# A change to a kernel

A Trainium2 kernel in Tile for eight cores. Each change is traced through the code before it is run; then its result is given, and at the end why.

## The inputs

From the reference program:

~~~python
D_MODEL = 2048
BATCH = 1
SEQ = 256
DEPTH = 2
CHUNK = 64
N_MIXERS = 2
N_LAYERS_A = (DEPTH + 1) // 2
N_LAYERS_B = DEPTH // 2
HEAD_DIM = 64
N_Q_HEADS = D_MODEL // HEAD_DIM
N_KV_HEADS = max(4, N_Q_HEADS // 8)
GQA_GROUP = N_Q_HEADS // N_KV_HEADS
WINDOW = 128
WIN_CHUNKS = WINDOW // CHUNK
QKV_WIDTH = (N_Q_HEADS + 2 * N_KV_HEADS) * HEAD_DIM
SGU_CHUNK = 128
SGU_WIDTH = D_MODEL
SGU_GROUPS = 16
SGU_GROUP_DIM = SGU_WIDTH // SGU_GROUPS
D_FF = -(-8 * D_MODEL // (3 * 256)) * 256
N_MOD = 6
EPS = 1e-6
NEG_INF = -1e30
kernel_name = "hybrid_swa_sink_gmlp_adaln_trunk"
_drawn_inputs = setup_float32
def setup_float32(seed: int = 0) -> dict:
    key = jax.random.key(0)
    ks = jax.random.split(key, 20)
    f32 = jnp.float32
    D = D_MODEL
    T = SGU_CHUNK
    nrm = lambda k, shape, s: jax.random.normal(k, shape, f32) * s
    return {
        "x": nrm(ks[0], (BATCH, SEQ, D), 1.0),
        "c": nrm(ks[1], (BATCH, D), 1.0),
        "w_ada": nrm(ks[2], (DEPTH, D, N_MOD * D), 0.5 * D ** -0.5),
        "b_ada": nrm(ks[3], (DEPTH, N_MOD * D), 0.02),
        "attn_w_qkv": nrm(ks[4], (N_LAYERS_A, D, QKV_WIDTH), D ** -0.5),
        "attn_q_gain": 1.0 + nrm(ks[5], (N_LAYERS_A, HEAD_DIM), 0.05),
        "attn_k_gain": 1.0 + nrm(ks[6], (N_LAYERS_A, HEAD_DIM), 0.05),
        "attn_sinks": nrm(ks[7], (N_LAYERS_A, N_Q_HEADS), 0.5),
        "attn_w_o": nrm(ks[8], (N_LAYERS_A, N_Q_HEADS * HEAD_DIM, D), (N_Q_HEADS * HEAD_DIM) ** -0.5),
        "sgu_w_in": nrm(ks[9], (N_LAYERS_B, D, 2 * SGU_WIDTH), D ** -0.5),
        "sgu_v_gain": 1.0 + nrm(ks[10], (N_LAYERS_B, SGU_WIDTH), 0.05),
        "sgu_w_s": nrm(ks[11], (N_LAYERS_B, SGU_GROUPS, T, T), T ** -0.5),
        "sgu_b_s": 1.0 + nrm(ks[12], (N_LAYERS_B, SGU_GROUPS, T), 0.05),
        "sgu_w_out": nrm(ks[13], (N_LAYERS_B, SGU_WIDTH, D), SGU_WIDTH ** -0.5),
        "ffn_w_gate": nrm(ks[14], (DEPTH, D, D_FF), D ** -0.5),
        "ffn_w_up": nrm(ks[15], (DEPTH, D, D_FF), D ** -0.5),
        "ffn_w_down": nrm(ks[16], (DEPTH, D_FF, D), D_FF ** -0.5),
    }
def setup_float32(seed=0):
    import zlib
    import numpy as np
    out = dict(_drawn_inputs(seed))
    spreads = {}
    factors = {'attn_q_gain': 8.0,
     'attn_k_gain': 8.0,
     'attn_sinks': 8.0,
     'sgu_v_gain': 6.197,
     'sgu_b_s': 5.385}
    for name, (base, spread) in spreads.items():
        noise = np.random.default_rng([zlib.crc32(name.encode()), seed]).standard_normal(out[name].shape)
        drawn = base * np.exp(spread * noise) if base else spread * noise
        out[name] = __import__('jax').numpy.asarray(drawn.astype(out[name].dtype))
    for name, factor in factors.items():
        out[name] = (out[name] * factor).astype(out[name].dtype)
    return out
def setup_inputs():
    return {k: jnp.asarray(v).astype(jnp.bfloat16) for k, v in setup_float32(0).items()}
~~~

## The kernel

This version passes the check below.

~~~python
import numpy as np
from concourse import mybir, bass
from concourse.masks import make_identity
R8 = ("core_a", "core_b", "hbm")
G = [list(range(8))]
BF = mybir.dt.bfloat16
F32 = mybir.dt.float32
AF = mybir.ActivationFunctionType
OP = mybir.AluOpType
AX = mybir.AxisListType
EPS = 1e-6
NEG = -1e30
def input_shard_spec():
    return {
        "x": (None, None, R8),
        "attn_sinks": (None, R8),
        "attn_w_o": (None, None, R8),
        "sgu_v_gain": (None, R8),
        "sgu_w_s": (None, R8, None, None),
        "sgu_b_s": (None, R8, None),
        "sgu_w_out": (None, None, R8),
        "ffn_w_gate": (None, None, R8),
        "ffn_w_up": (None, None, R8),
        "ffn_w_down": (None, R8, None),
    }
def _tables():
    p = np.arange(128)
    q = (p % 64)[:, None].astype(np.float64)
    c = np.arange(128)[None, :]
    d1 = np.abs(q + 64 - c)
    d2 = np.where(c < 64, np.abs(q - c), np.abs(q + 64 - (c - 64)))
    dist = np.concatenate([d1, d2], axis=1).astype(np.float32)
    cols = np.arange(16)[None, :]
    head = 4 * (cols // 2) + 2 * (cols % 2) + (p // 64)[:, None]
    slopes = (-(2.0 ** (-8.0 * (head + 1) / 32))).astype(np.float32)
    return dist, slopes
def kernel(tc, ins, outs):
    nc = tc.nc
    out = outs[0]
    x = ins["x"]
    dist_np, slopes_np = _tables()
    dist_d = nc.inline_tensor(dist_np, name="dist_tab")
    slope_d = nc.inline_tensor(slopes_np, name="slope_tab")
    pools = []
    def pool(*a, **k):
        cm = tc.tile_pool(*a, **k)
        p = cm.__enter__()
        pools.append(cm)
        return p
    cst = pool(name="cst", bufs=1)
    act = pool(name="act", bufs=1)
    wk = pool(name="wk", bufs=2)
    wts = pool(name="wts", bufs=1)
    ps = pool(name="ps", bufs=8, space=bass.MemoryType.PSUM)
    def bank(dtype=F32, name="bank"):
        n = 512 if dtype == F32 else 1024
        return ps.tile([128, n], dtype, tag="bank", name=name)
    ctx = tc.manual_schedule(engines={mybir.EngineType.SP, mybir.EngineType.PE, mybir.EngineType.Activation})
    ctx.__enter__()
    c_sb = cst.tile([16, 128], BF, name="c_sb")
    nc.scalar.dma_start(out=c_sb[:], in_=ins["c"][0, :].rearrange("(k p) -> k p", p=128))
    xo = cst.tile([128, 2, 256], BF, name="xo")
    nc.sync.dma_start(out=xo[:], in_=x[0, :, :].rearrange("(h p) f -> p h f", p=128))
    nc.scalar.preload_act_table_set("silu_and_others")
    ident = cst.tile([128, 128], BF, name="ident")
    make_identity(nc, ident[:])
    pid = nc.sync.partition_id()
    last = []
    def wdma(o, i):
        d = nc.sync.dma_start(out=o, in_=i)
        last.append(d)
        K = 3
        if len(last) > K:
            tc.add_manual_dep(
                d.ins, last[-1 - K].ins.name,
                mybir.DependencyInfo(mybir.DependencyClass.Sync, mybir.DependencyReason.DATA),
                reason="bounded load backlog",
            )
        return d
    def w8(name):
        return wts.tile([128, 16, 256], BF, tag="w8", bufs=6, name=name)
    def big(name):
        return act.tile([128, 16, 128], BF, tag="big", bufs=2, name=name)
    def big8(name):
        return act.tile([128, 8, 260], BF, tag="gat", bufs=4, name=name)
    def load_half(t, c0, n, src, parts=2):
        kk = 16 // parts
        for q in range(parts):
            wdma(t[:, kk * q:kk * q + kk, c0:c0 + n], src[128 * kk * q:128 * kk * (q + 1), :].rearrange("(k p) f -> p k f", p=128))
    wada = {}
    def load_ada(l, m):
        t = w8(f"ada{l}{m}")
        load_half(t, 0, 256, ins["w_ada"][l, :, bass.ds(pid * 256 + m * 2048, 256)])
        wada[l, m] = t
    ba_rows = cst.tile([24, 128], BF, name="ba_rows")
    load_ada(0, 1)
    for l in range(2):
        nc.sync.dma_start(
            out=ba_rows[12 * l:12 * l + 12, :],
            in_=ins["b_ada"][l, :].rearrange("(m r f) -> r m f", m=6, r=8)[bass.ds(pid, 1)].rearrange("o m (t p) -> (o m) t p", p=128),
        )
    load_ada(0, 0)
    wq = w8("wq")
    wkv = w8("wkv")
    wq_src = ins["attn_w_qkv"][0]
    load_half(wq, 0, 256, wq_src[:, bass.ds(pid * 256, 256)])
    kvh = pid // 2
    for cdst, base in ((0, 2048), (64, 2048), (128, 2304)):
        load_half(wkv, cdst, 64, wq_src[:, bass.ds(kvh * 64 + base, 64)], 1)
    wo = w8("wo")
    load_half(wo, 0, 256, ins["attn_w_o"][0, :, :])
    load_ada(0, 2)
    load_ada(0, 4)
    load_ada(0, 3)
    slope = cst.tile([128, 2], F32, name="slope")
    nc.sync.dma_start(out=slope[:], in_=slope_d[:, bass.ds(pid * 2, 2)])
    dist = cst.tile([128, 256], F32, name="dist")
    nc.scalar.dma_start(out=dist[:], in_=dist_d[:, :])
    sink_b = cst.tile([128, 2], BF, name="sink_b")
    gains_b = cst.tile([128, 2], BF, name="gains_b")
    for hh in range(2):
        nc.gpsimd.dma_start(
            out=sink_b[64 * hh:64 * hh + 64, :],
            in_=ins["attn_sinks"][0:1, :].rearrange("o (t hh) -> o hh t", hh=2)[:, hh, :].to_broadcast([64, 2]),
        )
        nc.gpsimd.dma_start(out=gains_b[64 * hh:64 * hh + 64, 0:1], in_=ins["attn_q_gain"][0, :].rearrange("(d o) -> d o", o=1))
        nc.gpsimd.dma_start(out=gains_b[64 * hh:64 * hh + 64, 1:2], in_=ins["attn_k_gain"][0, :].rearrange("(d o) -> d o", o=1))
    vg_b = cst.tile([128, 2], BF, name="vg_b")
    nc.gpsimd.dma_start(out=vg_b[:], in_=ins["sgu_v_gain"][0, :].rearrange("(t p) -> p t", p=128))
    bs_b = cst.tile([128, 2, 128], BF, name="bs_b")
    nc.gpsimd.dma_start(out=bs_b[:], in_=ins["sgu_b_s"][0:1, :, :].to_broadcast([128, 2, 128]))
    ws_sb = cst.tile([128, 2, 128], BF, name="ws_sb")
    nc.gpsimd.dma_start(out=ws_sb[:], in_=ins["sgu_w_s"][0, :, :, :].rearrange("g t s -> t g s"))
    wd = wts.tile([128, 6, 2048], BF, name="wd")
    nc.gpsimd.memset(wd[0:64, 5, :], 0.0)
    ats = []
    for h in range(2):
        at = act.tile([128, 6, 128], BF, name=f"ffact{h}")
        nc.gpsimd.memset(at[0:64, 5, :], 0.0)
        ats.append(at)
    ffw = {}
    def load_a(l):
        a = wts.tile([128, 16, 768], BF, tag="fa", bufs=2, name=f"fa{l}")
        b = wts.tile([128, 16, 640], BF, tag="fb", bufs=1, name=f"fb{l}")
        load_half(a, 0, 448, ins["ffn_w_gate"][l, :, 0:448], 4)
        load_half(b, 0, 384, ins["ffn_w_up"][l, :, 0:384], 4)
        ffw[l] = (a, b)
    def load_bd(l):
        a, b = ffw[l]
        load_half(b, 384, 256, ins["ffn_w_gate"][l, :, 448:704], 2)
        load_half(a, 448, 320, ins["ffn_w_up"][l, :, 384:704], 4)
        d_s = ins["ffn_w_down"][l]
        for k, lo in enumerate((0, 128, 256, 448, 576)):
            wdma(wd[:, k, :], d_s[lo:lo + 128, :])
        wdma(wd[64:128, 5, :], d_s[384:448, :])
    load_a(0)
    load_bd(0)
    load_ada(0, 5)
    load_ada(1, 1)
    load_ada(1, 0)
    wsg = {}
    for part, base in ((1, 2048), (0, 0)):
        wsg[part] = w8(f"wsg{part}")
        load_half(wsg[part], 0, 256, ins["sgu_w_in"][0, :, bass.ds(pid * 256 + base, 256)])
    load_ada(1, 2)
    wout = w8("wout")
    load_half(wout, 0, 256, ins["sgu_w_out"][0, :, :])
    load_ada(1, 4)
    load_ada(1, 3)
    load_a(1)
    load_ada(1, 5)
    ones = cst.tile([128, 128], BF, name="ones")
    nc.gpsimd.memset(ones[:], 1.0)
    blk = cst.tile([128, 128], BF, name="blk")
    nc.gpsimd.memset(blk[:], 0.0)
    nc.gpsimd.memset(blk[0:64, 0:64], 1.0 / 64)
    nc.gpsimd.memset(blk[64:128, 64:128], 1.0 / 64)
    onesf = cst.tile([128, 128], F32, name="onesf")
    nc.gpsimd.memset(onesf[:], 1.0)
    mhalf = cst.tile([128, 1], F32, name="mhalf")
    nc.gpsimd.memset(mhalf[:], -0.5)
    epsb = cst.tile([128, 1], F32, name="epsb")
    nc.gpsimd.memset(epsb[:], EPS)
    c_act = cst.tile([16, 128], BF, name="c_act")
    nc.scalar.activation(out=c_act[:], in_=c_sb[:], func=AF.Silu)
    nc.scalar.preload_act_table_set("natural_log_exp_and_others")
    b0 = bank(BF, "cT_ps")
    nc.tensor.transpose(b0[:, 0:16], c_act[:], ident[0:16, 0:16])
    cT = cst.tile([128, 16], BF, name="cT")
    nc.vector.tensor_copy(out=cT[:], in_=b0[:, 0:16])
    b1 = bank(BF, "ba_ps")
    nc.tensor.transpose(b1[:, 0:24], ba_rows[:], ident[0:24, 0:24])
    baT = cst.tile([128, 24], F32, name="baT")
    nc.vector.tensor_copy(out=baT[:], in_=b1[:, 0:24])
    mod = {}
    def ada(l, m, dst=None):
        w = wada[l, m]
        acc = bank(name="ada_ps")
        for t in range(2):
            for k in range(16):
                nc.tensor.matmul(acc[:, t:t + 1], lhsT=w[:, k, 128 * t:128 * t + 128], rhs=cT[:, k:k + 1], start=(k == 0), stop=(k == 15))
        if dst is None:
            o = cst.tile([128, 2], F32, name=f"mod{l}{m}")[:]
        else:
            o = dst
        i = 2 * (6 * l + m)
        if m in (1, 4):
            nc.vector.scalar_tensor_tensor(out=o, in0=acc[:, 0:2], scalar=1.0, in1=baT[:, i:i + 2], op0=OP.add, op1=OP.add)
        else:
            nc.vector.tensor_tensor(out=o, in0=acc[:, 0:2], in1=baT[:, i:i + 2], op=OP.add)
        mod[l, m] = o
    resT = act.tile([128, 2, 2, 128], F32, name="resT")
    bk = bank(BF, "xo_ps")
    for h in range(2):
        for t in range(2):
            nc.tensor.transpose(bk[:, (2 * h + t) * 128:(2 * h + t) * 128 + 128], xo[:, h, 128 * t:128 * t + 128], ident[:])
    nc.vector.tensor_copy(out=resT[:].rearrange("p h t r -> p (h t r)"), in_=bk[:, 0:512])
    gk = cst.tile([128, 1], F32, name="gk")
    nc.vector.scalar_tensor_tensor(out=gk[:], in0=gains_b[:, 0:1], scalar=0.125, in1=gains_b[:, 1:2], op0=OP.mult, op1=OP.mult)
    sink = cst.tile([128, 2], F32, name="sink")
    nc.vector.tensor_copy(out=sink[:], in_=sink_b[:])
    kb = act.tile([128, 256], BF, name="kb")
    kmid = act.tile([128, 128], BF, name="kmid")
    vb = act.tile([128, 2, 64], BF, name="vb")
    vmid = act.tile([128, 64], BF, name="vmid")
    qn = [None, None]
    shq = cst.tile([128, 4], F32, name="shq")
    shv = cst.tile([128, 64], F32, name="shv")
    qacc = [None, None]
    vacc = [None, None]
    def qkv_mm(h, j):
        g = xg[h][0]
        n = 129 if h == 0 else 128
        if j == 0:
            qacc[h] = bank(name="qkv_ps")
        if j < 3:
            w = wq[:, :, 128 * j:128 * j + 128] if j < 2 else wkv[:, :, 0:128]
            for k in range(16):
                nc.tensor.matmul(qacc[h][:, 132 * j:132 * j + n], lhsT=w[:, k, :], rhs=xk(g, k, n), start=(k == 0), stop=(k == 15))
            return
        vacc[h] = bank(name="v_ps")
        for k in range(16):
            nc.tensor.matmul(vacc[h][:, 0:64], lhsT=xk(g, k, 128), rhs=wkv[:, k, 128:192], start=(k == 0), stop=(k == 15))
        if h == 0:
            for k in range(16):
                nc.tensor.matmul(vacc[h][:, 64:128], lhsT=g[:, k // 2, 130 * (k % 2) + 128:130 * (k % 2) + 129].to_broadcast([128, 128]), rhs=wkv[:, k, 128:192], start=(k == 0), stop=(k == 15))
    def qk_norm(h):
        rsb, rsx = xg[h][1], xg[h][2]
        r = slice(128 * h, 128 * h + 128)
        a3 = qacc[h][:, 0:396].rearrange("p (j c) -> p j c", j=3)
        if h == 0:
            nc.vector.tensor_copy(out=shq[:, 0:3], in_=a3[:, :, 128])
            nc.vector.tensor_tensor(out=shq[:, 3:4], in0=shq[:, 2:3], in1=gk[:], op=OP.mult)
        tq = wk.tile([128, 3, 128], F32, name="tq")
        nc.vector.tensor_tensor(out=tq[:], in0=a3[:, :, 0:128], in1=rsb[:].unsqueeze(1).to_broadcast([128, 3, 128]), op=OP.mult)
        sq = wk.tile([128, 3, 128], BF, name="sq")
        for j in range(3):
            nc.scalar.activation(out=sq[:, j, :], in_=tq[:, j, :], func=AF.Square, bias=shq[:, j:j + 1])
        kg = wk.tile([128, 128], F32, name="kg")
        nc.vector.tensor_scalar(out=kg[:], in0=tq[:, 2, :], scalar1=gk[:], scalar2=shq[:, 3:4], op0=OP.mult, op1=OP.add)
        sp = bank(name="sqs_ps")
        nc.tensor.matmul(sp[:, 0:384], lhsT=blk[:], rhs=sq[:].rearrange("p j r -> p (j r)"), start=True, stop=True)
        rr = wk.tile([128, 3, 128], F32, name="rr", bufs=1)
        rf = rr[:].rearrange("p j r -> p (j r)")
        nc.scalar.activation(out=rf, in_=sp[:, 0:384], func=AF.Ln, bias=epsb[:])
        nc.scalar.activation(out=rf, in_=rf, func=AF.Exp, scale=-0.5)
        q = wk.tile([128, 2, 128], BF, name="qn")
        for j in range(2):
            nc.vector.scalar_tensor_tensor(out=q[:, j, :], in0=tq[:, j, :], scalar=shq[:, j:j + 1], in1=rr[:, j, :], op0=OP.add, op1=OP.mult)
        nc.vector.tensor_tensor(out=kb[:, r], in0=kg[:], in1=rr[:, 2, :], op=OP.mult)
        qn[h] = q
        if h == 0:
            nc.gpsimd.tensor_copy(out=kmid[:, 64:128], in_=kb[:, 64:128])
        else:
            nc.gpsimd.tensor_copy(out=kmid[:, 0:64], in_=kb[:, 128:192])
    def v_evac(h):
        rsx = xg[h][2]
        if h == 0:
            nc.vector.tensor_copy(out=shv[:], in_=vacc[h][:, 64:128])
        nc.vector.scalar_tensor_tensor(out=vb[:, h, :], in0=vacc[h][:, 0:64], scalar=rsx[:], in1=shv[:], op0=OP.mult, op1=OP.add)
        if h == 0:
            nc.gpsimd.tensor_copy(out=vmid[64:128, :], in_=vb[64:128, 0, :])
        else:
            nc.gpsimd.tensor_copy(out=vmid[0:64, :], in_=vb[0:64, 1, :])
    pns = [None, None]
    def attn_s(h):
        q = qn[h]
        sp = bank(name="s_ps")
        sb = wk.tile([128, 4, 128], F32, name="sb")
        keys = {0: kb[:, 0:64], 1: kb[:, 0:128], 2: kmid[:, :], 3: kb[:, 128:256]}
        for t in range(2):
            for nl in range(2):
                n = 2 * h + nl
                i = 2 * t + nl
                kk = keys[n]
                w = kk.shape[1]
                for hh in range(2):
                    pr = slice(64 * hh, 64 * hh + 64)
                    nc.tensor.matmul(sp[pr, 128 * i:128 * i + w], lhsT=q[pr, t, 64 * nl:64 * nl + 64], rhs=kk[pr, :], start=True, stop=True)
        for t in range(2):
            for nl in range(2):
                n = 2 * h + nl
                i = 2 * t + nl
                w = 64 if n == 0 else 128
                d0 = 128 if n in (0, 2) else 0
                if n == 0:
                    nc.gpsimd.memset(sb[:, i, 64:128], NEG)
                nc.vector.scalar_tensor_tensor(out=sb[:, i, 0:w], in0=dist[:, d0:d0 + w], scalar=slope[:, t:t + 1], in1=sp[:, 128 * i:128 * i + w], op0=OP.mult, op1=OP.add)
        mx = wk.tile([128, 4], F32, name="mx")
        nc.vector.reduce_max(out=mx[:], in_=sb[:], axis=AX.X)
        nm = wk.tile([128, 4], F32, name="nm")
        es = wk.tile([128, 4], F32, name="es")
        sm = wk.tile([128, 4], F32, name="sm")
        for t in range(2):
            nc.vector.tensor_scalar(out=nm[:, 2 * t:2 * t + 2], in0=mx[:, 2 * t:2 * t + 2], scalar1=sink[:, t:t + 1], scalar2=-1.0, op0=OP.max, op1=OP.mult)
        p = sb
        for i in range(4):
            nc.scalar.activation(out=p[:, i, :], in_=sb[:, i, :], func=AF.Exp, bias=nm[:, i:i + 1], accum_out=sm[:, i:i + 1])
        for t in range(2):
            nc.scalar.activation(out=es[:, 2 * t:2 * t + 2], in_=nm[:, 2 * t:2 * t + 2], func=AF.Exp, bias=sink[:, t:t + 1])
        nc.vector.tensor_tensor(out=sm[:], in0=sm[:], in1=es[:], op=OP.add)
        rc = wk.tile([128, 4], F32, name="rc")
        nc.vector.reciprocal(out=rc[:], in_=sm[:])
        pn = wk.tile([128, 4, 128], BF, name="pn", tag="h1k", bufs=4)
        for i in range(4):
            nc.vector.tensor_scalar(out=pn[:, i, :], in0=p[:, i, :], scalar1=rc[:, i:i + 1], scalar2=None, op0=OP.mult)
        pns[h] = pn
    def attn_v(h):
        pn = pns[h]
        pt = bank(BF, "pt_ps")
        for i in range(4):
            nc.tensor.transpose(pt[:, 128 * i:128 * i + 128], pn[:, i, :], ident[:])
        pT = wk.tile([128, 4, 128], BF, name="pT", tag="h1k", bufs=4)
        nc.vector.tensor_copy(out=pT[:].rearrange("p i q -> p (i q)"), in_=pt[:, 0:512])
        oa = bank(name="o_ps")
        vals = {0: vb[:, 0, :], 1: vb[:, 0, :], 2: vmid[:, :], 3: vb[:, 1, :]}
        for t in range(2):
            for nl in range(2):
                i = 2 * t + nl
                for hh in range(2):
                    nc.tensor.matmul(oa[64 * hh:64 * hh + 64, 128 * t + 64 * nl:128 * t + 64 * nl + 64], lhsT=vals[2 * h + nl], rhs=pT[:, i, 64 * hh:64 * hh + 64], start=True, stop=True)
        om = wk.tile([128, 256], BF, name="om", tag="om")
        nc.scalar.copy(out=om[:], in_=oa[:, 0:256])
        return om
    def gather(mine, name, n=256):
        g = big8(name)
        with tc.collective(replica_groups=G, shared_outs=[g[:]], sems=1) as cc:
            inc = cc.remote_dma_broadcast_einops(g[:, :, 0:n], mine, remote_sem=cc.sems[0], repeat="R p f -> S p R f")
            cc.wait_inc(cc.sems[0], inc, acquire=[g[:]])
        return g
    shm = {}
    def proj_res(h, w, g, gate):
        acc = bank(name="proj_ps")
        for t in range(2):
            for k in range(16):
                nc.tensor.matmul(acc[:, 128 * t:128 * t + 128], lhsT=w[:, k, 128 * t:128 * t + 128], rhs=g[:, k // 2, 128 * (k % 2):128 * (k % 2) + 128], start=(k == 0), stop=(k == 15))
        for t in range(2):
            nc.vector.scalar_tensor_tensor(out=resT[:, h, t, :], in0=acc[:, 128 * t:128 * t + 128], scalar=gate[:, t:t + 1], in1=resT[:, h, t, :], op0=OP.mult, op1=OP.add)
    def send_x(h, l, m_sh, m_sc):
        mine = wk.tile([128, 2, 130], BF, name="xs")
        for t in range(2):
            nc.scalar.activation(out=mine[:, t, 0:128], in_=resT[:, h, t, :], func=AF.Identity, scale=mod[l, m_sc][:, t:t + 1], bias=0.0)
        nc.gpsimd.tensor_copy(out=mine[:, :, 128], in_=mod[l, m_sh])
        nc.gpsimd.memset(mine[:, :, 129], 0.0)
        sq = wk.tile([128, 2, 128], BF, name="sqx", tag="sqx")
        nc.vector.tensor_tensor(out=sq[:], in0=resT[:, h, :, :], in1=resT[:, h, :, :], op=OP.mult)
        sp = bank(name="ssx_ps")
        for t in range(2):
            nc.tensor.matmul(sp[:, 0:1], lhsT=sq[:, t, :], rhs=ones[:, 0:1], start=(t == 0), stop=(t == 1))
        s0 = wk.tile([128, 1], F32, name="s0")
        nc.vector.tensor_copy(out=s0[:], in_=sp[:, 0:1])
        g = big8("xg")
        sa = act.tile([128, 8], F32, tag="sva", bufs=4, name="sa")
        with tc.collective(replica_groups=G, shared_outs=[g[:], sa[:]], sems=2) as cc:
            i2 = cc.remote_dma_broadcast_einops(sa[:].unsqueeze(2), s0[:], remote_sem=cc.sems[1], repeat="R p f -> S p R f")
            i1 = cc.remote_dma_broadcast_einops(g[:], mine[:].rearrange("p t r -> p (t r)"), remote_sem=cc.sems[0], repeat="R p f -> S p R f")
            cc.wait_inc(cc.sems[1], i2, acquire=[sa[:]])
            cc.wait_inc(cc.sems[0], i1, acquire=[g[:]])
        return g, sa
    def recv_x(g, sa):
        rs = wk.tile([128, 1], F32, name="rsx")
        nc.vector.reduce_sum(out=rs[:], in_=sa[:], axis=AX.X)
        nc.vector.tensor_scalar(out=rs[:], in0=rs[:], scalar1=1.0 / 2048, scalar2=EPS, op0=OP.mult, op1=OP.add)
        nc.gpsimd.tensor_tensor(out=rs[:], in0=rs[:], in1=mhalf[:], op=OP.pow)
        dg = wk.tile([128, 128], F32, name="dg")
        nc.vector.tensor_scalar(out=dg[:], in0=ident[:], scalar1=rs[:], scalar2=None, op0=OP.mult)
        tp = bank(name="rs_ps")
        nc.tensor.matmul(tp[:, 0:128], lhsT=onesf[:], rhs=dg[:], start=True, stop=True)
        rsb = wk.tile([128, 128], F32, name="rsb")
        nc.scalar.copy(out=rsb[:], in_=tp[:, 0:128])
        return g, rsb, rs
    def xk(g, k, n):
        return g[:, k // 2, 130 * (k % 2):130 * (k % 2) + n]
    def silu_pair(h, j, acc, g, rsb, shw):
        at = ats[h]
        v = acc[:].rearrange("p (i c) -> p i c", i=2)
        if h == 0:
            nc.vector.tensor_copy(out=shw[:, 2 * j:2 * j + 2], in_=v[:, :, 128])
        t1 = wk.tile([128, 2, 128], F32, name="t1", tag="t1")
        nc.vector.tensor_tensor(out=t1[:], in0=v[:, :, 0:128], in1=rsb[:].unsqueeze(1).to_broadcast([128, 2, 128]), op=OP.mult)
        s = wk.tile([128, 128], F32, name="sil", tag="sil", bufs=4)
        nc.scalar.activation(out=s[:], in_=t1[:, 0, :], func=AF.Silu, bias=shw[:, 2 * j:2 * j + 1])
        nc.vector.scalar_tensor_tensor(out=at[:, j, :], in0=t1[:, 1, :], scalar=shw[:, 2 * j + 1:2 * j + 2], in1=s[:], op0=OP.add, op1=OP.mult)
    def ffn_gu(h, l, j, shw):
        g, rsb = xg[h][0], xg[h][1]
        n = 129 if h == 0 else 128
        acc = bank(name="gu_ps")
        a, b = ffw[l]
        if j < 5:
            pair = ((a, 128 * j), (b, 128 * j)) if j < 3 else ((b, 384 + 128 * (j - 3)), (a, 512 + 128 * (j - 3)))
            for i, (w, o) in enumerate(pair):
                for k in range(16):
                    nc.tensor.matmul(acc[:, 256 * i:256 * i + n], lhsT=w[:, k, o:o + 128], rhs=xk(g, k, n), start=(k == 0), stop=(k == 15))
            silu_pair(h, j, acc, g, rsb, shw)
            return
        at = ats[h]
        for k in range(16):
            nc.tensor.matmul(acc[:, 0:n], lhsT=a[:, k, 384:512], rhs=xk(g, k, n), start=(k == 0), stop=(k == 15))
        if h == 0:
            nc.vector.tensor_copy(out=shw[:, 10:11], in_=acc[:, 128:129])
        t1 = wk.tile([128, 128], F32, name="t1b", tag="sil", bufs=4)
        nc.vector.tensor_tensor(out=t1[:], in0=acc[:, 0:128], in1=rsb[:], op=OP.mult)
        s = wk.tile([128, 128], F32, name="silb", tag="sil", bufs=4)
        nc.scalar.activation(out=s[64:128, :], in_=t1[0:64, :], func=AF.Silu, bias=shw[0:64, 10:11])
        nc.vector.scalar_tensor_tensor(out=at[64:128, 5, :], in0=t1[64:128, :], scalar=shw[64:128, 10:11], in1=s[64:128, :], op0=OP.add, op1=OP.mult)
    def ffn_down(h):
        d, at = wd, ats[h]
        dp = big("dp")
        for q in range(4):
            acc = bank(name="dn_ps")
            for j in range(4):
                f = 4 * q + j
                for k in range(6):
                    nc.tensor.matmul(acc[:, 128 * j:128 * j + 128], lhsT=d[:, k, 128 * f:128 * f + 128], rhs=at[:, k, :], start=(k == 0), stop=(k == 5))
            eng = nc.vector.tensor_copy if q % 2 else nc.scalar.copy
            eng(out=dp[:, 4 * q:4 * q + 4, 0:128], in_=acc[:].rearrange("p (j r) -> p j r", r=128))
        return dp
    def send_red(dp):
        rv = big8("rv")
        with tc.collective(replica_groups=G, shared_outs=[rv[:]], sems=1) as cc:
            inc = cc.remote_dma_broadcast_einops(rv[:, :, 0:256].rearrange("p s (t r) -> p s t r", t=2), dp[:, :, :].rearrange("p (s t) r -> p s t r", s=8), remote_sem=cc.sems[0], rearrange="R p S t f -> S p R t f")
            cc.wait_inc(cc.sems[0], inc, acquire=[rv[:]])
        return rv
    def recv_red(h, rv, gate):
        acc = bank(name="red_ps")
        for r in range(8):
            nc.tensor.matmul(acc[:, 0:256], lhsT=ident[:], rhs=rv[:, r, 0:256], start=(r == 0), stop=(r == 7))
        for t in range(2):
            nc.vector.scalar_tensor_tensor(out=resT[:, h, t, :], in0=acc[:, 128 * t:128 * t + 128], scalar=gate[:, t:t + 1], in1=resT[:, h, t, :], op0=OP.mult, op1=OP.add)
    shz = cst.tile([128, 4], F32, name="shz")
    zz = [{}, {}]
    sgv = [None, None]
    def sgu_z(h, part):
        g, rsb = xg[h][0], xg[h][1]
        n = 129 if h == 0 else 128
        acc = bank(name="z_ps")
        for t in range(2):
            for k in range(16):
                nc.tensor.matmul(acc[:, 256 * t:256 * t + n], lhsT=wsg[part][:, k, 128 * t:128 * t + 128], rhs=xk(g, k, n), start=(k == 0), stop=(k == 15))
        v = acc[:].rearrange("p (i c) -> p i c", i=2)
        if h == 0:
            nc.vector.tensor_copy(out=shz[:, 2 * part:2 * part + 2], in_=v[:, :, 128])
        t1 = wk.tile([128, 2, 128], F32, name="zt", tag="t1")
        nc.vector.tensor_tensor(out=t1[:], in0=v[:, :, 0:128], in1=rsb[:].unsqueeze(1).to_broadcast([128, 2, 128]), op=OP.mult)
        z = wk.tile([128, 2, 128], BF, name=f"z{part}", tag="h1k", bufs=4)
        for t in range(2):
            nc.scalar.activation(out=z[:, t, :], in_=t1[:, t, :], func=AF.Gelu, bias=shz[:, 2 * part + t:2 * part + t + 1])
        zz[h][part] = z
    def sgu_v(h):
        z = zz[h][1]
        sq = wk.tile([128, 2, 128], BF, name="sqv", tag="sqx")
        nc.vector.tensor_tensor(out=sq[:], in0=z[:], in1=z[:], op=OP.mult)
        sp = bank(name="ssv_ps")
        for t in range(2):
            nc.tensor.matmul(sp[:, 0:1], lhsT=sq[:, t, :], rhs=ones[:, 0:1], start=(t == 0), stop=(t == 1))
        s0 = wk.tile([128, 1], F32, name="sv0")
        nc.vector.tensor_copy(out=s0[:], in_=sp[:, 0:1])
        sva = act.tile([128, 8], F32, tag="sva", bufs=4, name="sva")
        with tc.collective(replica_groups=G, shared_outs=[sva[:]], sems=1) as cc:
            inc = cc.remote_dma_broadcast_einops(sva[:].unsqueeze(2), s0[:], remote_sem=cc.sems[0], repeat="R p f -> S p R f")
            cc.wait_inc(cc.sems[0], inc, acquire=[sva[:]])
        vt = bank(BF, "vt_ps")
        for t in range(2):
            nc.tensor.transpose(vt[:, 128 * t:128 * t + 128], z[:, t, :], ident[:])
        sgv[h] = (sva, vt)
    def sgu_mix(h):
        sva, vt = sgv[h]
        rv = wk.tile([128, 1], F32, name="rv1")
        nc.vector.reduce_sum(out=rv[:], in_=sva[:], axis=AX.X)
        nc.vector.tensor_scalar(out=rv[:], in0=rv[:], scalar1=1.0 / 2048, scalar2=EPS, op0=OP.mult, op1=OP.add)
        nc.gpsimd.tensor_tensor(out=rv[:], in0=rv[:], in1=mhalf[:], op=OP.pow)
        vs = wk.tile([128, 256], BF, name="vs", tag="vs")
        nc.vector.tensor_scalar(out=vs[:], in0=vt[:, 0:256], scalar1=rv[:], scalar2=None, op0=OP.mult)
        sv = bank(name="sv_ps")
        ym = wk.tile([128, 256], BF, name="ym", tag="om")
        for t in range(2):
            nc.tensor.matmul(sv[:, 128 * t:128 * t + 128], lhsT=vs[:, 128 * t:128 * t + 128], rhs=wsT[:, t, :], start=True, stop=True)
        for t in range(2):
            yt = wk.tile([128, 128], F32, name="yt", tag="sil", bufs=4)
            nc.vector.scalar_tensor_tensor(out=yt[:], in0=sv[:, 128 * t:128 * t + 128], scalar=vg[:, t:t + 1], in1=bs_b[:, t, :], op0=OP.mult, op1=OP.add)
            nc.vector.tensor_tensor(out=ym[:, 128 * t:128 * t + 128], in0=yt[:], in1=zz[h][0][:, t, :], op=OP.mult)
        return ym
    xg = [None, None]
    dps = [None, None]
    og = [None, None]
    def send(h, l, a, b):
        xg[h] = send_x(h, l, a, b)
    def recv(h):
        xg[h] = recv_x(*xg[h])
    ada(0, 1)
    ada(0, 0)
    send(0, 0, 0, 1)
    send(1, 0, 0, 1)
    recv(0)
    for j in range(4):
        qkv_mm(0, j)
    recv(1)
    qkv_mm(1, 0)
    qk_norm(0)
    v_evac(0)
    qkv_mm(1, 1)
    attn_s(0)
    qkv_mm(1, 2)
    qkv_mm(1, 3)
    qk_norm(1)
    v_evac(1)
    og[0] = gather(attn_v(0)[:], "og")
    attn_s(1)
    ada(0, 2)
    ada(0, 4)
    ada(0, 3)
    proj_res(0, wo, og[0], mod[0, 2])
    send(0, 0, 3, 4)
    og[1] = gather(attn_v(1)[:], "og")
    nc.scalar.preload_act_table_set("silu_and_others")
    proj_res(1, wo, og[1], mod[0, 2])
    send(1, 0, 3, 4)
    shw0 = cst.tile([128, 11], F32, name="shw0")
    shw1 = cst.tile([128, 11], F32, name="shw1")
    recv(0)
    for j in range(6):
        ffn_gu(0, 0, j, shw0)
    recv(1)
    dps[0] = send_red(ffn_down(0))
    for j in range(3):
        ffn_gu(1, 0, j, shw0)
    ada(0, 5)
    ada(1, 1)
    ada(1, 0)
    recv_red(0, dps[0], mod[0, 5])
    for j in range(3, 6):
        ffn_gu(1, 0, j, shw0)
    send(0, 1, 0, 1)
    nc.scalar.preload_act_table_set("gelu_and_others")
    dps[1] = send_red(ffn_down(1))
    load_bd(1)
    wsT = cst.tile([128, 2, 128], BF, name="wsT")
    bk = bank(BF, "ws_ps")
    for g in range(2):
        nc.tensor.transpose(bk[:, 128 * g:128 * g + 128], ws_sb[:, g, :], ident[:])
    nc.vector.tensor_copy(out=wsT[:].rearrange("p g t -> p (g t)"), in_=bk[:, 0:256])
    nc.gpsimd.memset(wsT[64:128, :, 0:64], 0.0)
    vg = cst.tile([128, 2], F32, name="vg")
    nc.vector.tensor_copy(out=vg[:], in_=vg_b[:])
    recv(0)
    sgu_z(0, 1)
    recv_red(1, dps[1], mod[0, 5])
    send(1, 1, 0, 1)
    sgu_z(0, 0)
    sgu_v(0)
    ada(1, 2)
    recv(1)
    sgu_z(1, 1)
    og[0] = gather(sgu_mix(0)[:], "yg")
    sgu_z(1, 0)
    sgu_v(1)
    nc.scalar.preload_act_table_set("silu_and_others")
    ada(1, 4)
    ada(1, 3)
    proj_res(0, wout, og[0], mod[1, 2])
    send(0, 1, 3, 4)
    og[1] = gather(sgu_mix(1)[:], "yg")
    proj_res(1, wout, og[1], mod[1, 2])
    send(1, 1, 3, 4)
    recv(0)
    for j in range(6):
        ffn_gu(0, 1, j, shw1)
    recv(1)
    dps[0] = send_red(ffn_down(0))
    for j in range(3):
        ffn_gu(1, 1, j, shw1)
    ada(1, 5)
    for j in range(3, 6):
        ffn_gu(1, 1, j, shw1)
    def final(h):
        recv_red(h, dps[h], mod[1, 5])
        fb = wk.tile([128, 2, 128], BF, name="fb", tag="vs")
        nc.scalar.copy(out=fb[:], in_=resT[:, h, :, :])
        ft = bank(BF, "ft_ps")
        for t in range(2):
            nc.tensor.transpose(ft[:, 128 * t:128 * t + 128], fb[:, t, :], ident[:])
        fm = wk.tile([128, 256], BF, name="fm", tag="vs")
        nc.vector.tensor_copy(out=fm[:], in_=ft[:, 0:256])
        fg = gather(fm[:], "fg")
        nc.sync.dma_start(out=out[0, 128 * h:128 * h + 128, :].rearrange("r (c f) -> r c f", c=8), in_=fg[:, :, 0:256])
    dps[1] = send_red(ffn_down(1))
    final(0)
    final(1)
    ctx.__exit__(None, None, None)
    for cm in reversed(pools):
        cm.__exit__(None, None, None)
~~~

## The check

Each version is built for the chip and then run in the instruction-level simulator with its race detector on. The run must end, and the outputs must be finite and agree with the reference within bounds. A version can fail by a data race, a semaphore race, a deadlock, NaN or inf, wrong values, a read of memory that it has not written, or a refusal by the build. The simulator fills memory that was never written with NaN and refuses most reads of bytes that still belong to an earlier tile. Tile gives a tile its slot at its first write; tiles of one tag take their slots in the order in which the code first writes them, while other ready work may be reordered; a deadlock over slots is found when the kernel is built.

## Change 1, to the kernel above

~~~diff
--- before.py
+++ after.py
@@ -81,12 +81,20 @@
         return wts.tile([128, 16, 256], BF, tag="w8", bufs=6, name=name)
     def big(name):
         return act.tile([128, 16, 128], BF, tag="big", bufs=2, name=name)
-    def big8(name):
-        return act.tile([128, 8, 260], BF, tag="gat", bufs=4, name=name)
     def load_half(t, c0, n, src, parts=2):
         kk = 16 // parts
         for q in range(parts):
             wdma(t[:, kk * q:kk * q + kk, c0:c0 + n], src[128 * kk * q:128 * kk * (q + 1), :].rearrange("(k p) f -> p k f", p=128))
+    gat = [act.tile([128, 8, 260], BF, name=f"gat{i}") for i in range(4)]
+    stat = [act.tile([128, 8], F32, name=f"stat{i}") for i in range(4)]
+    turn = {"g": 0, "s": 0}
+    col = tc.collective(replica_groups=G, shared_outs=[t[:] for t in gat + stat], sems=28)
+    cc = col.__enter__()
+    sems = list(cc.sems)
+    def take(kind):
+        i = turn[kind]
+        turn[kind] += 1
+        return (gat if kind == "g" else stat)[i % 4], sems.pop(0)
     wada = {}
     def load_ada(l, m):
         t = w8(f"ada{l}{m}")
@@ -343,10 +351,9 @@
         nc.scalar.copy(out=om[:], in_=oa[:, 0:256])
         return om
     def gather(mine, name, n=256):
-        g = big8(name)
-        with tc.collective(replica_groups=G, shared_outs=[g[:]], sems=1) as cc:
-            inc = cc.remote_dma_broadcast_einops(g[:, :, 0:n], mine, remote_sem=cc.sems[0], repeat="R p f -> S p R f")
-            cc.wait_inc(cc.sems[0], inc, acquire=[g[:]])
+        g, sem = take("g")
+        inc = cc.remote_dma_broadcast_einops(g[:, :, 0:n], mine, remote_sem=sem, repeat="R p f -> S p R f")
+        cc.wait_inc(sem, inc, acquire=[g[:]])
         return g
     shm = {}
     def proj_res(h, w, g, gate):
@@ -369,13 +376,12 @@
             nc.tensor.matmul(sp[:, 0:1], lhsT=sq[:, t, :], rhs=ones[:, 0:1], start=(t == 0), stop=(t == 1))
         s0 = wk.tile([128, 1], F32, name="s0")
         nc.vector.tensor_copy(out=s0[:], in_=sp[:, 0:1])
-        g = big8("xg")
-        sa = act.tile([128, 8], F32, tag="sva", bufs=4, name="sa")
-        with tc.collective(replica_groups=G, shared_outs=[g[:], sa[:]], sems=2) as cc:
-            i2 = cc.remote_dma_broadcast_einops(sa[:].unsqueeze(2), s0[:], remote_sem=cc.sems[1], repeat="R p f -> S p R f")
-            i1 = cc.remote_dma_broadcast_einops(g[:], mine[:].rearrange("p t r -> p (t r)"), remote_sem=cc.sems[0], repeat="R p f -> S p R f")
-            cc.wait_inc(cc.sems[1], i2, acquire=[sa[:]])
-            cc.wait_inc(cc.sems[0], i1, acquire=[g[:]])
+        g, gsem = take("g")
+        sa, ssem = take("s")
+        i2 = cc.remote_dma_broadcast_einops(sa[:].unsqueeze(2), s0[:], remote_sem=ssem, repeat="R p f -> S p R f")
+        i1 = cc.remote_dma_broadcast_einops(g[:], mine[:].rearrange("p t r -> p (t r)"), remote_sem=gsem, repeat="R p f -> S p R f")
+        cc.wait_inc(ssem, i2, acquire=[sa[:]])
+        cc.wait_inc(gsem, i1, acquire=[g[:]])
         return g, sa
     def recv_x(g, sa):
         rs = wk.tile([128, 1], F32, name="rsx")
@@ -436,10 +442,9 @@
             eng(out=dp[:, 4 * q:4 * q + 4, 0:128], in_=acc[:].rearrange("p (j r) -> p j r", r=128))
         return dp
     def send_red(dp):
-        rv = big8("rv")
-        with tc.collective(replica_groups=G, shared_outs=[rv[:]], sems=1) as cc:
-            inc = cc.remote_dma_broadcast_einops(rv[:, :, 0:256].rearrange("p s (t r) -> p s t r", t=2), dp[:, :, :].rearrange("p (s t) r -> p s t r", s=8), remote_sem=cc.sems[0], rearrange="R p S t f -> S p R t f")
-            cc.wait_inc(cc.sems[0], inc, acquire=[rv[:]])
+        rv, sem = take("g")
+        inc = cc.remote_dma_broadcast_einops(rv[:, :, 0:256].rearrange("p s (t r) -> p s t r", t=2), dp[:, :, :].rearrange("p (s t) r -> p s t r", s=8), remote_sem=sem, rearrange="R p S t f -> S p R t f")
+        cc.wait_inc(sem, inc, acquire=[rv[:]])
         return rv
     def recv_red(h, rv, gate):
         acc = bank(name="red_ps")
@@ -475,10 +480,9 @@
             nc.tensor.matmul(sp[:, 0:1], lhsT=sq[:, t, :], rhs=ones[:, 0:1], start=(t == 0), stop=(t == 1))
         s0 = wk.tile([128, 1], F32, name="sv0")
         nc.vector.tensor_copy(out=s0[:], in_=sp[:, 0:1])
-        sva = act.tile([128, 8], F32, tag="sva", bufs=4, name="sva")
-        with tc.collective(replica_groups=G, shared_outs=[sva[:]], sems=1) as cc:
-            inc = cc.remote_dma_broadcast_einops(sva[:].unsqueeze(2), s0[:], remote_sem=cc.sems[0], repeat="R p f -> S p R f")
-            cc.wait_inc(cc.sems[0], inc, acquire=[sva[:]])
+        sva, sem = take("s")
+        inc = cc.remote_dma_broadcast_einops(sva[:].unsqueeze(2), s0[:], remote_sem=sem, repeat="R p f -> S p R f")
+        cc.wait_inc(sem, inc, acquire=[sva[:]])
         vt = bank(BF, "vt_ps")
         for t in range(2):
             nc.tensor.transpose(vt[:, 128 * t:128 * t + 128], z[:, t, :], ident[:])
@@ -606,6 +610,7 @@
     dps[1] = send_red(ffn_down(1))
     final(0)
     final(1)
+    col.__exit__(None, None, None)
     ctx.__exit__(None, None, None)
     for cm in reversed(pools):
         cm.__exit__(None, None, None)
~~~

### Trace

1. The diff in order.
 - `big8` and tag `gat` (bufs=4) go away.
 - Four fixed tiles `gat0..3` [128, 8, 260] BF and four `stat0..3` [128, 8] F32 arrive. One `tc.collective` with `sems=28` is entered before the loads. `take` hands out buffer i % 4 and a fresh semaphore.
 - `gather`: its own collective goes, `take("g")` comes.
 - `send_x`: its collective with two semaphores goes, `take("g")` and `take("s")` come.
 - `send_red`: its collective goes, `take("g")` comes.
 - `sgu_v`: tag `sva` and its collective go, `take("s")` comes.
 - The end: `col.__exit__` after `final(1)`.

2. Does the semaphore list run out? The g takes are 8 in `send`, 6 in `gather` (og, og, yg, yg, fg, fg) and 4 in `send_red`, which makes 18. The s takes are 8 in `send` and 2 in `sgu_v`, which makes 10. The sum is 28, equal to `sems=28`. Each semaphore serves one broadcast and one `wait_inc`, so no increment of another transfer can meet a wait. No semaphore race follows.

3. Space and names. The old tag held 4 × 4160 bytes per partition, and the four tiles hold the same. The four small tiles replace the four slots of `sva`. Names differ per tile, as with `ffact{h}`, so the `act` pool with bufs=1 keeps them apart. Columns 256..259 of a gat tile are read only under xg use (`xk` up to 130+129), where the whole `g[:]` is sent, 2 × 130 columns, with column 129 zeroed. `gather` and `send_red` users read only 0:256. No unwritten byte is read.

4. What left with the removed blocks? Each previous collective had its own `shared_outs` for its own tile, with the peers' ready signals belonging to that collective. Now there is one entry for all 28 uses. A core's own reads before its own reuse are visible to dependency tracking on its own instructions. A peer's reads are not. For a buffer used at take n and again at n + 4, the question is whether every peer P has finished reading take n before core C writes take n + 4 into P. Here, with no later ready signal and no blocking wait, what can show that is data that P sent after those reads and C consumed before its write.

5. The g takes: 0 send h0; 1 send h1; 2 og0; 3 send h0 FFN; 4 og1; 5 send h1 FFN; 6 red h0; 7 send h0 layer 1; 8 red h1; 9 send h1 layer 1; 10 yg0; 11 send h0 FFN; 12 yg1; 13 send h1 FFN; 14 red h0; 15 red h1; 16 fg0; 17 fg1.

6. First trips. Take 4 overwrites gat0, read by `qkv_mm(0, j)`. On C, PE runs `proj_res(0, wo, og[0], ...)` before `attn_v(1)`, and PE is in `manual_schedule`; the tensor engine page of the Trainium skill has matmuls complete in program order. That projection needs take 2 from P, which P sent after `attn_v(0)`, behind all its `qkv_mm(0, j)`. Ordered. Take 5 over gat1: C needs take 4 from P, sent after P's `qkv_mm(1, j)`. Ordered. Take 6 over gat2: C's `ffn_down(0)` needs take 3 from P, sent after P's `proj_res(0)`. Take 7 over gat3: C's `recv_red(0, ...)` needs take 6 from P, sent after P's `ffn_gu(0, 0, j)`. Ordered.

7. Middle trips. Take 8 over gat0 (og1): `ffn_gu(1, ...)` consumed take 5 from P, sent after its `proj_res(1)`. Take 9 over gat1 needs take 8, behind P's `ffn_gu(1, 0, j)`. Take 10 over gat2: take 7 from P follows its `recv_red(0)`. Take 11 over gat3: take 10 from P needs `zz[0][0]` and `zz[0][1]`, both made from reads of gat3. Take 12 over gat0: take 9 from P follows its `recv_red(1)`. Take 13 over gat1: take 12 from P follows both `sgu_z(1, ...)`. Take 14 over gat2: take 11 from P follows its `proj_res(0, wout, ...)`. All ordered by data.

8. Take 15 over gat3. Its earlier content is take 11, read by P in `ffn_gu(0, 1, j)` for j = 0..5. On C the order is `ffn_gu(0, 1, j)`, `send_red(ffn_down(0))`, `ffn_gu(1, 1, j)` for j = 0..2, `ada(1, 5)`, `ffn_gu(1, 1, j)` for j = 3..5, then `dps[1] = send_red(ffn_down(1))`, then `final(0)`. What has C consumed from P before the write? Take 13 is the latest. P issues take 13 in `send(1, 1, 3, 4)`, which precedes `recv(0)` and P's `ffn_gu(0, 1, j)`. Take 14 from P would prove the reads finished, but C first consumes it in `recv_red(0, dps[0], ...)` inside `final(0)`, after `ffn_down(1)` on PE.

9. Could the `wait_inc` of take 14 hold C's later broadcast anyway? Its `acquire=[rv[:]]` names gat2. Take 15 reads `dp` and writes gat3, so no printed data edge leads from that wait to take 15. Which queue carries the wait is left out, and the Trainium skill does not say. On the printed dependencies P may still be reading gat3 in `ffn_gu(0, 1, 5)` when C's partial sums land there. C would have to be roughly one FFN half ahead, so values may survive, yet nothing orders the pair.

10. Last takes. Take 16 over gat0: C's `recv_red(0)` in `final(0)` needs take 14 from P, which follows P's `proj_res(1)`. Take 17 over gat1 needs take 15 from P, sent after P's `ffn_gu(1, 1, j)`. Both ordered.

11. Stat buffers. Take s4 over stat0: red h0 from P follows its `recv(0)`, whose `rsb` feeds the activations. s5 over stat1 likewise via red h1. s6 and s7 over stat2 and stat3: the layer 1 sends from P follow its FFN, which used `rsb` from those stats. s8 and s9 need yg0 and yg1 from P, behind its layer 1 `recv`. All ordered.

12. Weighing. The operands, counts and space hold, and seventeen g takes are safe or first uses. Take 15 into gat3 meets a peer's FFN reads of take 11 with only take 13 between the cores. That is an unordered remote write against reads of the same SBUF bytes, present in the dependency structure whatever the timing, and it is the fault a race detector would be expected to report first. The one doubt is an ordering by the unseen queue of the waits.

Verdict before the run: it fails with a data race (chance of passing: 21 in 100).

### Result

The version failed with a data race.

~~~text
concourse.bass_interp.WorkerRaceCondition: Worker process crashed during simulation: 1 (exit code 1), 2 (exit code 1), 3 (exit code 1), 4 (exit code 1), 5 (exit code -15), 6 (exit code 1), 7 (exit code -9)
Worker 1 raised bass_rust.RaceCondition: Multi-core race on gat3_126: prior op issued by core 0, current op issued by core 4 (detected on core 0)
WRITE(gat3_126) without proper synchronization with prior op READ(gat3_126) which is core 0 PE instruction #3125, but this WRITE is only synchronized with core 0 PE instructions through #2786.
Prior Instruction I-2424 :  PE Matmult out=[dt.float32@gu_ps_2415_set:[[512, 128], [1, 129]]] in=[dt.bfloat16@gat3_126_set+1040:[[2080, 128], [1, 129]], dt.bfloat16@fa1_235_set+6528:[[12288, 128], [1, 128]]] start_tensor_calc=False stop_tensor_calc=False tile_size=(128, 128) tile_position=(0, 0) ldweights=False  layer=timed_kernel
Current Instruction I-2907 :  PL RemoteDMABroadcastHostgenTriggerAnt wait:S[Activation_88]>=89 out=[dt.bfloat16@gat3_126_set:[[2080, 128], [260, 8], [1, 256]]] in=[dt.bfloat16@dp_2802_set:[[2048, 128], [1, 2048]]] contiguous_bytes=512 remote_sem=126 remote_sem_name=collective_25_88 local_sem_update=SyncUpdate(sync_type='semaphore', id=151, ant_name='DMAHOSTGEN2_88', update_mode='sem-add-imm', update_value=16, update_reg=None) src_stride_d=512 src_stride_i=262144 src_stride_j=0 dst_stride_s=520 dst_stride_i=262144 dst_stride_j=0 dim_i=128 dim_j=1 dst_shared=False cce=0 cce_dtype=0 replica_group [cut]
Prior Instruction Traceback:
File "kernel.py", line 591, in kernel
ffn_gu(0, 1, j, shw1)
File "kernel.py", line 424, in ffn_gu
nc.tensor.matmul(acc[:, 0:n], lhsT=a[:, k, 384:512], rhs=xk(g, k, n), start=(k == 0), stop=(k == 15))
~~~

## Trying a fix

Step 8 found it: `gat3_126` is take 11's buffer, core 0's PE read #3125 is `ffn_gu(0, 1, 5)` at k=8, and core 4's write from `dp_2802` on `collective_25_88` is take 15, synchronized only through #2786. Take 14 must be consumed before `ffn_down(1)`.

~~~diff
--- before.py
+++ after.py
@@ -598,5 +598,4 @@
         ffn_gu(1, 1, j, shw1)
     def final(h):
-        recv_red(h, dps[h], mod[1, 5])
         fb = wk.tile([128, 2, 128], BF, name="fb", tag="vs")
         nc.scalar.copy(out=fb[:], in_=resT[:, h, :, :])
@@ -608,6 +607,8 @@
         fg = gather(fm[:], "fg")
         nc.sync.dma_start(out=out[0, 128 * h:128 * h + 128, :].rearrange("r (c f) -> r c f", c=8), in_=fg[:, :, 0:256])
+    recv_red(0, dps[0], mod[1, 5])
     dps[1] = send_red(ffn_down(1))
     final(0)
+    recv_red(1, dps[1], mod[1, 5])
     final(1)
     col.__exit__(None, None, None)
~~~

PE now waits for take 14 from every core before `ffn_down(1)`, and each core sends take 14 behind its `ffn_gu(0, 1, j)` reads, so take 15 follows them. No cycle arises, since take 14 needs nothing from take 15. Counts and space stay the same. Takes 16 and 17, which the first error may have hidden, still follow takes 14 and 15 by data through `resT`. The remaining risk is an edge the detector sees differently. Chance of passing: 90 in 100.

The patched version passed the check.

The run confirms that the race is gone and that takes 16 and 17 hid no second fault; the patched version was not run on a chip. The patch cures the fault and keeps the whole change. It gives up running `ffn_down(1)` before take 14 has landed. "Take 14 must be consumed before `ffn_down(1)`" holds for this placement; `block_collective=True` on the `cc.wait_inc` in `send_red` would instead hold the later sends of the collective until take 14 has landed; that form was not run.

## Why change 1 failed

A peer's reads of a buffer count as finished for a send only if that send is ordered after the arrival of something that the peer sent after them. The `cc.wait_inc` of take 14 does not give that order: by default it only declares a count and holds no engine, so it delays users of its own buffer and no other send. Core 4 first used take 14 in `recv_red(0, ...)`, after `ffn_down(1)`, so its take 15 could go out while core 0 still read gat3. Before the change each call of `gather`, `send_x`, `send_red` and `sgu_v` had its own collective, whose ready signals from the peers covered its buffers.

The missing order is in the program itself, so on a chip a core far enough ahead could overwrite gat3 while a peer still reads it; this was not run on a chip.

The trace in hindsight. The forecast was right, and step 8 decided it. Recounted: 8 + 6 + 4 = 18 g takes and 8 + 2 = 10 s takes, equal to `sems=28`; every other reuse in steps 6, 7, 10 and 11 is ordered by data, with take 4 also resting on the PE program order that step 6 names, and take 16 on the same order in the peer, whose `proj_res(1, wout, ...)` comes before its `ffn_down(0)`. The patched version orders take 15 in that same way. Step 9 left open which queue carries the wait; the default form of `cc.wait_inc` executes nothing on any queue, and the result agrees with that.

To carry over. When per-transfer collectives are merged into one over fixed buffers, check for each reuse that this core's send is ordered after the arrival of something that every peer sent after its last read of that buffer, be it data consumed, a ready signal or a blocking wait; a default `wait_inc` on another buffer gives no such order by itself.
